# A change to a kernel

A Trainium2 kernel in raw Bass. Each change is traced through the code before it is run; then its result is given, and at the end why.

## The inputs

From the reference program:

~~~python
D_MODEL = 1024
BATCH = 1
SEQ = 512
DEPTH = 1
N_MEM = 256
CONV_CH = D_MODEL
CONV_WIDTH = 31
N_HEADS = 8
HEAD_DIM = D_MODEL // N_HEADS
ATTN_W = N_HEADS * HEAD_DIM
IDX_HEADS = 8
IDX_DIM = 64
TOPK_MAX = 256
Q_BLOCK = 128
X_HEADS = 4
X_HEAD_DIM = 128
X_W = X_HEADS * X_HEAD_DIM
D_FF = 4 * D_MODEL
EPS = 1e-6
IN_SIZES = (CONV_CH, CONV_CH, ATTN_W, ATTN_W, ATTN_W, IDX_HEADS * IDX_DIM, IDX_DIM, IDX_HEADS, D_MODEL, D_MODEL)
IN_WIDTH = sum(IN_SIZES)
ML_HEADS = 4
ML_QK = 64
ML_V = 128
ML_CONV = 4
ML_CHUNK = 64
MLA_HEADS = 8
MLA_NOPE = 64
MLA_ROPE = 32
MLA_V = 64
MLA_Q_RANK = 256
MLA_KV_RANK = 128
ROPE_THETA = 10000.0
D_FF_2 = 4 * D_MODEL
ML_WIDTH = ML_HEADS * ML_V
MLA_WIDTH = MLA_HEADS * MLA_V
MIX_WIDTH = ML_WIDTH + MLA_WIDTH
QK_COLS = 2 * ML_HEADS * ML_QK
GATE_COLS = 2 * ML_HEADS
IN_WIDTH_2 = QK_COLS + 2 * ML_WIDTH + GATE_COLS + MLA_Q_RANK + MLA_KV_RANK + MLA_ROPE
_drawn_inputs = setup_inputs
def setup_inputs(seed=0):
    out = dict(first_inputs(seed))
    for name, value in second_inputs(seed + 1).items():
        if name != "x":
            out[name + "_2"] = value
    return out
def setup_inputs(seed=0):
    import zlib
    import numpy as np
    out = dict(_drawn_inputs(seed))
    spreads = {}
    factors = {'norm_mix_g': 3.359,
     'b_gate': 8.0,
     'conv_ln_g': 5.128,
     'conv_ln_b': 5.342,
     'norm_x_g': 8.0,
     'norm_mem_g': 8.0,
     'conv_b_2': 15.195,
     'q_norm_2': 7.379,
     'kv_norm_2': 2.695,
     'norm_ffn_g': 4.187,
     'ml_head_norm_2': 7.511}
    for name, (base, spread) in spreads.items():
        noise = np.random.default_rng([zlib.crc32(name.encode()), seed]).standard_normal(out[name].shape)
        drawn = base * np.exp(spread * noise) if base else spread * noise
        out[name] = jnp.asarray(drawn.astype(out[name].dtype))
    for name, factor in factors.items():
        out[name] = (out[name] * factor).astype(out[name].dtype)
    return out
~~~

## The kernel

This version passes the check below. Parts that the changes do not touch are left out, as marked.

~~~python
from contextlib import ExitStack
import numpy as np
import concourse.bass as bass
from concourse import mybir
ALU = mybir.AluOpType
ACT = mybir.ActivationFunctionType
AX = mybir.AxisListType
F32 = mybir.dt.float32
F32R = mybir.dt.float32r
I32 = mybir.dt.int32
P = 128
D = 1024
KB = D // P
T = 512
TB = T // P
# ... lines 16 to 18 left out
TAPS = 31
PAD = TAPS - 1
HEADS = 8
IDX_HEADS = 8
IDX_DIM = 64
TOPK = 128
XH = 4
ML_HEADS = 4
# ... lines 27 to 29 left out
MLA_HEADS = 8
NOPE = 64
ROPE = 32
MLA_V = 64
FF_GROUPS = 4
RING = 4
AHEAD = 3
# ... lines 37 to 39 left out
TAKEN = -3.4e38
# ... lines 41 to 44 left out
CH = {}
_n = 0
for _name, _count in STAGES:
    CH[_name] = _n
# ... lines 49 to 70 left out
CONSTS = [("ident", P), ("ones", P), ("bias", T), ("maskT", P), ("misc", 8)]
# ... lines 72 to 76 left out
NCONST = _n
# ... lines 78 to 81 left out
PI_MID = float(np.float32(np.floor((TWO_PI - PI_HI) * 2.0 ** 21) / 2.0 ** 21))
PI_LO = float(np.float32(TWO_PI - PI_HI - PI_MID))
ROUND = 12582912.0
SEMAPHORES = """
angles centred cn_hi_done cn_ready cn_scaled conv_done convact_ready cq_squared f_hi f_ready f_sq
floors_done gains_ready gate_step gated gates_done gates_turned gcols_done hg_hi hg_ready ki_split
# ... lines 88 to 94 stand in the diff
ssq_added ssqg_added start_hi start_ready start_scaled stat_ready stat_root tap_done topk_done topk_step
uq_out vm_rows wi_copied wi_turned x2_done x2_gained y_pool y_scaled y_written rows_done
"""
CO_BESIDE = 3
ML_EVERY, ML_START = 7, 3
ML_END = ML_EVERY * (ML_HEADS - 1) + ML_START + 13
# ... lines 101 to 107 left out
LN_ADD_AT, LN_MEAN_AT, LN_VAR_AT, LN_SCALE_AT, LN_SILU_AT, LN_SPLIT_AT = 2, 4, 9, 12, 16, 17
# ... lines 109 to 115 left out
def program(nc, stream, xT, memT, cols_in, consts_in, pos_in, out):
    with ExitStack() as ctx:
        def sem(name):
            return ctx.enter_context(nc.semaphore(name))
        def at(name, shape, offset, dt=F32):
            return nc.alloc_sbuf_tensor_at(name, shape, dt, offset=offset)
        W0, A0, B0, C0 = 2048, 34816, 67584, 101376
# ... lines 123 to 130 left out
        c_hi = at("c_hi", [P, KB, T], C0, F32R)
        c_lo = at("c_lo", [P, KB, T], C0 + 16384, F32R)
# ... lines 133 to 143 left out
        bias = at("bias", [P, TB, T], BIAS0)
        kxT = at("kxT", [P, XH, M], KX0)
        vx = at("vx", [P, MB, XH * P], KX0 + 4096)
        probs = at("probs", [P, 2, T], TMP0 + 4096)
        probsT = at("probsT", [P, 2, T], TMP0 + 8192)
        cols = at("cols", [P, NCOLS], CON0)
        consts = at("consts", [P, NCONST], CON0 + 1792)
        small0 = CON0 + 1792 + NCONST * 4
        top8 = at("top8", [P, 3, 8], small0)
        wiT = at("wiT", [P, TB, IDX_HEADS], small0 + 96)
# ... lines 154 to 160 stand in the diff
        fcols = at("fcols", [P, TB, ML_HEADS], small0 + 2656)
        mcol = at("mcol", [P, 4, TB], small0 + 2720)
        ncol = at("ncol", [P, TB], small0 + 2784)
        spread = at("spread", [P, TB, P], TMP0 + 8192)
        x_raw = at("x_raw", [P, KB, T], G0)
        xu_hi = at("xu_hi", [P, KB, T], C0, F32R)
        xu_lo = at("xu_lo", [P, KB, T], C0 + 16384, F32R)
# ... lines 168 to 173 left out
        product = at("product", [P, PRODUCTS, T], C0 + 20480)
        qi_parts = at("qi_parts", [P, IDX_HEADS, T], C0, F32R)
        ki_hi = at("ki_hi", [P, T], C0 + 16384, F32R)
        ki_lo = at("ki_lo", [P, T], C0 + 18432, F32R)
        wi_rows = at("wi_rows", [P, T], C0 + 26624)
        relu = at("relu", [P, 2, T], TMP0)
        score = bias
        ln_rstd = at("ln_rstd", [P, T], small0 + 480)
        ln_sq = at("ln_sq", [P, KB, T], B0)
        qxT = at("qxT", [P, XH, T], G0)
        xo_hi = at("xo_hi", [P, XH, T], C0, F32R)
        xo_lo = at("xo_lo", [P, XH, T], C0 + 16384, F32R)
# ... lines 186 to 197 left out
        q_ml = [at(f"q_ml{h}", [P, T], o) for h, o in enumerate((G0, G0 + 4128, G0 + 2080, G0 + 6208))]
        v_ml = at("v_ml", [P, TB, ML_HEADS * ML_V], G0 + 16448)
        v_mla = [at(f"v_mla{i}", [P, TB // 2, MLA_HEADS * MLA_V], o) for i, o in enumerate((B0 + 22528, G0 + 24640))]
        qh = at("qh", [P, MLA_HEADS, T], BIAS0)
        kh = at("kh", [P, MLA_HEADS, T], C0)
# ... lines 203 to 213 left out
        ml_square = at("ml_square", [P, T], B0 + 20480)
        ml_spread = at("ml_spread", [P, TB, P], C0 + 24576)
        hml = at("hml", [P, 2, T], QK0 + 4096)
        mix_hi = [a_hi[:, k, :] for k in range(KB)]
        mix_lo = [a_lo[:, k, :] for k in range(KB)]
        for k, hi, lo in ((4, B0 + 28672, B0 + 30720), (0, B0 + 2048, B0 + 4096), (5, C0 + 26624, C0 + 28672),
# ... lines 220 to 225 stand in the diff
        def col(name, i=0, n=1, p0=0, p1=P):
            return cols[p0:p1, COL[name] + i:COL[name] + i + n]
        def con(name, n, i=0, p0=0, p1=P):
            return consts[p0:p1, CON[name] + i:CON[name] + i + n]
        ident = con("ident", P)
        ones = con("ones", P)
        eps = con("misc", 1, EPS_COL)
        ps = [ctx.enter_context(nc.psum_tensor(f"bank{i}", [P, 512], F32)) for i in range(8)]
# ... lines 234 to 237 left out
        chunk_done = sem("chunk_done")
# ... lines 239 to 246 left out
        sems = {n: sem(n) for n in SEMAPHORES.split()}
# ... lines 248 to 250 left out
        DSA_G, X_G, MLA_G = 0, HEADS, HEADS + XH
        def keys_of(G, qb):
            return M if X_G <= G < MLA_G else (qb + 1) * P
        def scale_of(G):
            if G < MLA_G:
                return float(P) ** -0.5
            return float(NOPE + ROPE) ** -0.5
        def bias_of(G, qb):
            n = keys_of(G, qb)
            if G < X_G and qb > 0:
                return bias[:, qb, 0:n]
            if G < X_G or G >= MLA_G:
                return con("bias", n, T - n)
            return con("bias", n, 0)
# ... lines 265 to 277 stand in the diff
        def _(sp):
            for j, pieces in enumerate(((0, 1), (2,), (3,), ())):
                sp.dma_start(w_raw[:, j, :], stream[j]).then_inc(raw_landed[j], 16)
                for i in pieces:
                    sp.dma_start(x_raw[:, 2 * i:2 * i + 2, :], xT[:, 2 * i:2 * i + 2, :]).then_inc(x_landed[i], 16)
            sp.dma_start(consts[:, :], consts_in).then_inc(consts_landed, 16)
            sp.dma_start(mem_raw[:, :, :], memT).then_inc(mem_landed, 16)
            with sp.Fori(1, CHUNKS // RING) as i:
                for j in range(RING):
                    sp.wait_ge(chunk_done, RING * i + j - (RING - 1))
# ... lines 288 to 298 left out
        def _(pool):
            nc.gpsimd.memset(conv_in[:, :, 0:PAD], 0.0).then_inc(sems["pad_zeroed"], 1)
            def remainder(c, j):
                pool.wait_ge(w_hi_done, c + 1)
                nc.gpsimd.tensor_tensor(w_lo[:, j, :], w_raw[:, j, :], w_hi[:, j, :].bitcast(F32),
                                        ALU.subtract).then_inc(w_lo_done, 1)
# ... lines 305 to 328 left out
            after = CH["ATT"] + AHEAD
# ... lines 330 to 335 left out
            pool.wait_ge(sems["pv_done"], 4 * MLA_G)
# ... lines 337 to 356 left out
            def ml_lo(h):
                pool.wait_ge(sems["ml_hi"], h + 1)
                if h == 1:
                    pool.wait_ge(sems["rope_done"], MLA_HEADS)
# ... lines 361 to 387 left out
        def _(pe):
            def mm(o, l, r, start=True, stop=True):
                return nc.tensor.matmul(o, l, r, start=start, stop=stop)
# ... lines 391 to 399 left out
            def chunk(c, slot, o, bank, hi, lo, width=T, ready=None, base=0, first=None, ks=range(KB)):
# ... lines 401 to 409 left out
                if ks[-1] == KB - 1:
                    m.then_inc(chunk_done, 1)
# ... lines 412 to 422 left out
            def token_major(c0, o0, blocks, hi, lo, ready=None, base=0, beside=None):
                for t in range(RING):
# ... lines 425 to 443 left out
                    m.then_inc(chunk_done, 1)
# ... lines 445 to 450 left out
            def token_scales(squares, src, n, part=None, last=None):
                if part in (None, 0):
# ... lines 453 to 455 left out
                    for tb in range(TB):
                        b = slice(tb * P, (tb + 1) * P)
                        m = mm(ps[STAT][:, tb:tb + 1], src[:, b], ones[:, 0:1], True, last is None)
                        if last is not None:
                            m = mm(ps[STAT][:, tb:tb + 1], last[1][:, b], ones[:, 0:1], False, True)
                    m.then_inc(sems["stat_ready"], 1)
                if part in (None, 1):
                    pe.wait_ge(sems["spread_done"], n)
                    for tb in range(TB):
                        m = mm(ps[5][:, tb * P:(tb + 1) * P], ones, spread[:, tb, :])
                    m.then_inc(sems["scales_ready"], 1)
            def attend(G0, n_heads, score, value, hook=None):
                n_units = 4 * n_heads
                def scores(n):
                    U, G, qb = 4 * G0 + n, G0 + n // 4, n % 4
                    if U >= 2:
                        pe.wait_ge(sems["p_ready"], U - 1)
                    score(G, qb, ps[4 + U % 2][:, 0:keys_of(G, qb)]).then_inc(sems["s_ready"], 1)
                def turn(n):
# ... lines 475 to 481 stand in the diff
                    m.then_inc(sems["pT_ready"], 1)
                def values_out(n):
                    U, G, qb = 4 * G0 + n, G0 + n // 4, n % 4
                    pe.wait_ge(sems["pT_copied"], U + 1)
                    if qb == 0 and G > 0:
                        pe.wait_ge(sems["o_ready"], G)
                    nk = keys_of(G, qb) // P
                    for kb in range(nk):
                        m = mm(out_of(G)[0][:, qb * P:(qb + 1) * P], value(G, kb),
                               probsT[:, U % 2, kb * P:(kb + 1) * P], kb == 0, kb == nk - 1)
                    m.then_inc(sems["pv_done"], 1)
                scores(0)
                scores(1)
                for n in range(n_units):
                    if n + 2 < n_units:
                        scores(n + 2)
                    if hook is not None:
                        hook(n)
                    turn(n)
                    if n >= 1:
                        values_out(n - 1)
                values_out(n_units - 1)
# ... lines 504 to 510 left out
            token_major(CH["V"], O["V"], TB, xu_hi, xu_lo, sems["start_ready"], 0, x_scales(0, 3))
# ... lines 512 to 532 left out
            def mem_values(t, b):
# ... lines 534 to 547 left out
                elif b == MB - 1:
                    m.then_inc(chunk_done, 1)
            for n in range(3 * IDX_HEADS):
# ... lines 551 to 559 left out
                mm(o, qi_parts[r, h, b], ki_lo[r, keys], False, True).then_inc(sems["logits_ready"], 1)
# ... lines 561 to 581 left out
            def dsa_hook(n):
# ... lines 583 to 589 left out
                if n in (LN_MEAN_AT, LN_VAR_AT):
                    pe.wait_ge(sems["ln_added"], (KB - 1) * (1 if n == LN_MEAN_AT else 2))
                    mm(ps[3][:, :], ones, ln_rstd[:, :]).then_inc(sems["ln_sum"], 1)
# ... lines 593 to 601 left out
            stage("AO", KB, c_hi, c_lo, ready=sems["o_ready"])
# ... lines 603 to 623 left out
            for j in range(XH):
                c = CH["OX"] + j
                pe.wait_ge(w_lo_done, c + 1)
                for r in range(2):
                    o = O["OX"] + 2 * j + r
                    bank_free(o)
                    for k in range(XH):
                        if j == 0 and r == 0:
                            pe.wait_ge(sems["o_ready"], X_G + k + 1)
# ... lines 633 to 635 left out
                    if r == 0:
                        m.then_inc(sems["ox_first"], 1)
                m.then_inc(chunk_done, 1)
            def feed_forward(name, s, hset, norm):
                c0, o0 = CH[name], O[name]
                def ff_chunk(g, j, ready=None, base=0, ks=range(KB)):
                    hi, lo = (a_hi, a_lo) if j < KB else (b_hi, b_lo)
# ... lines 643 to 671 left out
            for t in range(2):
# ... lines 673 to 685 left out
                m.then_inc(chunk_done, 1)
# ... lines 687 to 695 left out
            for j in range(TB):
# ... lines 697 to 701 left out
                m.then_inc(chunk_done if j == TB - 1 else sems["kv_values_done"], 1)
# ... lines 703 to 712 left out
            def values_step(tb, k):
# ... lines 714 to 724 left out
                if tb == TB - 1 and k % 2 == 1:
                    m.then_inc(chunk_done, 1)
# ... lines 727 to 742 left out
            def ml_step(h, st):
# ... lines 744 to 759 left out
                if 4 <= st < 4 + TB:
# ... lines 761 to 770 left out
                    for qb in range(jb, TB):
                        m = mm(dn[:, qb:qb + 1], part[:, (qb - jb) * P:(qb - jb + 1) * P], ones[:, 0:1],
                               jb == 0 and qb == 0, jb == TB - 1)
                    m.then_inc(sems["ml_out"], 1)
                if st == 8:
                    pe.wait_ge(sems["ml_sq"], h + 1)
                    pe.wait_ge(sems["ml_den"], h + 1)
                    for tb in range(TB):
                        m = mm(dn[:, TB + tb:TB + tb + 1], ml_square[:, tb * P:(tb + 1) * P], ones[:, 0:1])
                    m.then_inc(sems["ml_sum"], 1)
                if st == 10:
                    pe.wait_ge(sems["ml_spread"], h + 1)
                    for tb in range(TB):
                        m = mm(dn[:, tb * P:(tb + 1) * P], ones, ml_spread[:, tb, :])
                    m.then_inc(sems["ml_scale"], 1)
            def ml_hook(n):
                if n == GATES_AT:
                    turn_gates()
                beside(n)
                for h in range(ML_HEADS):
                    ml_step(h, n - ML_START - ML_EVERY * h)
            def mla_score(G, qb, o):
                h = G - MLA_G
                if qb == 0:
                    pe.wait_ge(sems["rope_done"], h + 1)
# ... lines 796 to 803 stand in the diff
                if i == 0:
                    pe.wait_ge(w_lo_done, c + 1)
# ... lines 806 to 812 stand in the diff
                    pe.wait_ge(sems["ml_ready"], k + 1)
                elif j == 0:
                    pe.wait_ge(sems["o_ready"], MLA_G + 2 * (k - ML_HEADS) + 2)
                m = three(wo_bank(j)[:, :], w_slot(w_hi, c % RING, k), w_slot(w_lo, c % RING, k),
                          mix_hi[k], mix_lo[k], i == 0, i == KB - 1)
                if i == KB - 1:
                    m.then_inc(chunk_done, 1)
            for n in range(4 * MLA_HEADS, ML_END):
                ml_hook(n)
                for u in range(3 * (n - 4 * MLA_HEADS), 3 * (n - 4 * MLA_HEADS) + 3):
                    if u < 12:
                        wo_step(u // 6, u % 6)
# ... lines 825 to 828 left out
            def norm_pre_mlp(k):
                pe.wait_ge(sems["res_sq"], 4 * KB + k + 1)
                mm(ps[STAT][:, :], ones, sq[:, k % 2, :], k == 0, k == KB - 1).then_inc(sems["post_summed"], 1)
# ... lines 832 to 835 left out
        def _(act):
            A = nc.scalar
            rounded = [0]
            def round_chunk(c, slot, turn):
                act.wait_ge(raw_landed[slot], 16 * turn)
                if not isinstance(c, int) or c >= RING:
                    act.wait_ge(chunk_done, c - (RING - 1))
                A.copy(w_hi[:, slot, :], w_raw[:, slot, :]).then_inc(w_hi_done, 1)
# ... lines 844 to 848 left out
            def root(n, dst, bank, scale, width=T, sums=None):
# ... lines 850 to 853 left out
                A.activation(dst, ps[bank][:, 0:width], ACT.Sqrt, bias=eps, scale=scale).then_inc(sems["stat_root"], 1)
            def empty(c, o, dst, rows=slice(0, P), width=T, row_block=None):
                if row_block is None:
                    act.wait_ge(chunk_done, c + 1)
                else:
                    act.wait_ge(sems["rows_done"], row_block + 1)
                A.copy(dst, ps[o % RING][rows, 0:width]).then_inc(evac_act, 1)
            def attend(G0, n_heads, hook=None, after=None):
                n_units = 4 * n_heads
                def exps(n):
                    U, G, qb = 4 * G0 + n, G0 + n // 4, n % 4
                    act.wait_ge(sems["s_masked"], U + 1)
                    if U >= 2:
                        act.wait_ge(sems["pT_ready"], U - 1)
                    r = slice(0, keys_of(G, qb))
                    A.activation(probs[:, U % 2, r], ps[4 + U % 2][:, r], ACT.Exp, bias=negmax[:, U % 2:U % 2 + 1],
                                 scale=-1.0, accum_out=rowsum[:, U % 2:U % 2 + 1]).then_inc(sems["p_ready"], 1)
                def turned(n):
                    U, G, qb = 4 * G0 + n, G0 + n // 4, n % 4
                    act.wait_ge(sems["pT_ready"], U + 1)
                    if U >= 2:
                        act.wait_ge(sems["pv_done"], U - 1)
                    r = slice(0, keys_of(G, qb))
                    A.copy(probsT[:, U % 2, r], turned_bank(U)[:, r]).then_inc(sems["pT_copied"], 1)
# ... lines 878 to 885 stand in the diff
                for n in range(n_units):
                    if hook is not None:
                        hook(n)
                    turned(n)
                    if n + 2 < n_units:
                        exps(n + 2)
                    if n % 4 == 0 and n >= 4:
                        out_hi(G0 + n // 4 - 1)
                    if after is not None:
                        after(n)
                out_hi(G0 + n_heads - 1)
# ... lines 897 to 899 left out
            for i in range(RING):
                act.wait_ge(x_landed[i], 16)
                for k in (2 * i, 2 * i + 1):
                    A.activation(xu_hi[:, k, :], x_raw[:, k, :], ACT.Copy, scale=col("norm_mix_g", k)
# ... lines 904 to 912 left out
            def values_out(half):
                for b in range(TB):
                    if b < TB - 1:
                        act.wait_ge(sems["rows_done"], half * (TB - 1) + b + 1)
                    else:
                        act.wait_ge(chunk_done, CH["V"] + 4 * half + 4)
                    if half == 0 and b == 0:
                        act.wait_ge(sems["rstd_ready"], 1)
                    A.activation(values[:, b, half * T:(half + 1) * T], ps[(O["V"] + 4 * half + b) % RING][:, :], ACT.Copy,
                                 scale=ncol[:, b:b + 1]).then_inc(evac_act, 1)
            values_out(0)
            round_to(CH["V"] + 4)
            for k in range(KB):
                act.wait_ge(sems["start_scaled"], k + 1)
                A.copy(a_hi[:, k, :], x_raw[:, k, :]).then_inc(sems["start_hi"], 1)
# ... lines 928 to 938 left out
            for j in range(4):
                round_to(CH["QI"] + j)
                act.wait_ge(chunk_done, CH["QI"] + j + 1)
                bank = ps[(O["QI"] + j) % RING]
                A.copy(qi_parts[low, 2 * j, :], bank[low, :])
                A.copy(qi_parts[high, 2 * j + 1, :], bank[high, :]).then_inc(evac_act, 1)
            round_to(CH["KI"])
            act.wait_ge(chunk_done, CH["KI"] + 1)
# ... lines 947 to 951 left out
            for n in range(3 * IDX_HEADS):
# ... lines 953 to 956 left out
                A.activation(relu[:, n % 2, 0:(qb + 1) * P], ps[6 + n % 2][:, 0:(qb + 1) * P], ACT.Relu,
                             scale=float(IDX_DIM) ** -0.5).then_inc(sems["relu_ready"], 1)
# ... lines 959 to 968 left out
            def make_products(i):
                if not 0 <= i < len(TAPS_AT):
                    return
                if i == 0:
                    for j in range(POOL_BLOCKS):
                        act.wait_ge(sems["pool_gated"], j + 1)
                        A.activation(conv_io[:, j, :], conv_in[:, j, 0:T], ACT.Identity, bias=col("conv_b", j),
                                     scale=col("conv_w", j * TAPS)).then_inc(sems["products"], 1)
                for _ in range(TAPS_AT[i]):
# ... lines 978 to 981 left out
                    A.activation(product[:, n % PRODUCTS, :], conv_in[:, j, k:k + T], ACT.Copy,
                                 scale=col("conv_w", j * TAPS + k)).then_inc(sems["products"], 1)
                    made[0] += 1
            for j in range(16):
                c, o = CH["C"] + j, O["C"] + j
                round_to(c)
                act.wait_ge(chunk_done, c + 1)
                if j % 2 == 0:
                    A.activation(conv_io[:, j // 2, :], ps[o % RING][:, :], ACT.Sigmoid).then_inc(evac_act, 1)
                else:
                    A.copy(conv_in[:, j // 2, PAD:PAD + T], ps[o % RING][:, :]).then_inc(evac_act, 1)
                make_products(j - TAPS_FROM)
            for j in range(16):
                c, o = CH["G"] + j, O["G"] + j
                round_to(c)
                act.wait_ge(chunk_done, c + 1)
                gate = (gate_c if j < KB else gate_a)[:, j % KB, :]
                A.activation(gate, ps[o % RING][:, :], ACT.Sigmoid, bias=col("b_gate", j)).then_inc(evac_act, 1)
                make_products(16 + j - TAPS_FROM)
            def empty_qk(n):
                c = CH["ATT"] + n
                round_to(c)
                act.wait_ge(chunk_done, c + 1)
                dst = (qT if n % 2 == 0 else kT)[:, (n // 2) % 2, :]
                A.copy(dst, ps[n % 2][:, :]).then_inc(evac_act, 1)
            def dsa_hook(n):
# ... lines 1008 to 1027 left out
                if 0 <= n - LN_SPLIT_AT < KB:
                    k = n - LN_SPLIT_AT
                    act.wait_ge(sems["ln_silu"], k + 1)
                    A.copy(b_hi[:, k, :], conv_io[:, k, :]).then_inc(sems["ln_hi"], 1)
# ... lines 1032 to 1034 left out
            act.wait_ge(sems["pv_done"], 4 * X_G)
# ... lines 1036 to 1041 left out
                A.copy(a_hi[:, j, :], gate_c[:, j, :]).then_inc(sems["mix_hi"], 1)
# ... lines 1043 to 1072 left out
            def ff_group(name, s, g, last=None, beside=None):
                c0, o0 = CH[name], O[name]
                for j in range(2 * KB):
# ... lines 1076 to 1083 left out
                    if j < KB:
# ... lines 1085 to 1091 left out
                        A.copy(b_hi[:, j, :], ff_f[:, j % 2, :]).then_inc(sems["f_hi"], 1)
# ... lines 1093 to 1100 left out
            act.wait_ge(sems["pv_done"], 4 * MLA_G)
# ... lines 1102 to 1115 left out
            A.activation(sq[:, 0, :], sq[:, 0, :], ACT.Sqrt, bias=eps).then_inc(sems["stat_root"], 1)
# ... lines 1117 to 1125 left out
            A.copy(gt[g4, 1, :], krT[32:32 + ML_HEADS, :]).then_inc(sems["gate_step"], 1)
# ... lines 1127 to 1130 left out
            A.activation(gt[g4, 2, :], gt[g4, 2, :], ACT.Exp, scale=-1.0).then_inc(sems["gate_step"], 1)
# ... lines 1132 to 1134 left out
            A.copy(rot[NOPE:NOPE + ROPE, 1, :], krT[96:128, :]).then_inc(sems["kr_moved"], 1)
# ... lines 1136 to 1139 left out
            for i in range(3):
                act.wait_ge(sems["cn_scaled"], i + 1)
                A.copy(cn_hi[:, i, :], cq[:, i, :]).then_inc(sems["cn_hi_done"], 1)
            round_to(CH["QK"] + 2)
            round_to(CH["QK"] + 3)
            def open_gate(j):
                act.wait_ge(evac_dve, (O["OA"] if j == 0 else O["OM"] + j - 1) + 1 - DVE_FROM)
                A.activation(ogate[:, j, :], ogate[:, j, :], ACT.Sigmoid).then_inc(sems["o_gated"], 1)
            for t in range(2):
# ... lines 1149 to 1151 left out
                A.copy(qh[0:NOPE, 4 * t + 1, :], ps[(o + 2) % RING][NOPE:2 * NOPE, :]).then_inc(sems["q_moved"], 1)
                act.wait_ge(chunk_done, c + 1)
                A.copy(qh[0:NOPE, 4 * t + 3, :], ps[(o + 3) % RING][NOPE:2 * NOPE, :]).then_inc(sems["q_moved"], 1)
# ... lines 1155 to 1160 left out
                for i in range(4):
                    A.copy(qh[rr, 4 * t + i, :], qrot[ROPE * i:ROPE * (i + 1), t, :]).then_inc(sems["q_roped"], 1)
# ... lines 1163 to 1166 left out
            def ml_step(h, st):
                if st == 0:
# ... lines 1169 to 1171 left out
                    A.copy(mrow[:, :], ps[3][:, :]).then_inc(sems["ml_mrow"], 1)
                if 2 <= st < 2 + TB:
# ... lines 1174 to 1180 left out
                    if jb < TB - 1:
                        m = A.activation(decay[:, u % 2, P:T - jb * P], mrow[:, (jb + 1) * P:T], ACT.Exp,
                                         bias=g, scale=-1.0)
                    m.then_inc(sems["ml_decay"], 1)
                if st == 7:
                    act.wait_ge(sems["ml_out"], 4 * (h + 1))
                    if h >= 1:
                        act.wait_ge(sems["ml_sum"], h)
                    A.activation(ml_square[:, :], ps[0][:, :], ACT.Square).then_inc(sems["ml_sq"], 1)
                if st == 8:
                    act.wait_ge(sems["ml_var"], h + 1)
                    A.activation(mcol[:, 3, :], mcol[:, 2, :], ACT.Sqrt).then_inc(sems["ml_root"], 1)
                if st == 11:
                    act.wait_ge(sems["ml_gated"], h + 1)
                    if h == 2:
                        act.wait_ge(chunk_done, CH["WO"])
                    A.copy(mix_hi[h], hml[:, h % 2, :]).then_inc(sems["ml_hi"], 1)
            cast_at = {9: CH["VM"] + 2, 10: CH["VM"] + 3, 11: CH["OM"], 16: CH["OM"] + 1, 22: CH["OM"] + 2, 28: CH["WO"]}
            def ml_hook(n):
                if n == GATES_AT + 1:
                    act.wait_ge(sems["gcols_done"], 1)
                    A.activation(fcols[:, :, :], gcols[:, 1, :, :], ACT.Exp, scale=-1.0).then_inc(sems["floors_done"], 1)
                if n in cast_at:
                    round_to(cast_at[n])
                for h in range(ML_HEADS):
                    ml_step(h, n - ML_START - ML_EVERY * h)
                for i, j in enumerate(SILU_AT.get(n, ())):
                    act.wait_ge(sems["ml_conv"], ML_TAPS * (len(SILU_AT[4]) * (n > 4) + i + 1))
                    if j >= 2:
                        A.activation(qk_ml[:, j, :], qk_ml[:, j, :], ACT.Silu).then_inc(sems["qk_silu"], 1)
                        continue
                    act.wait_ge(sems["q_zeroed"], 2 * (j + 1))
                    for e in range(2):
                        r = slice(ML_QK * e, ML_QK * e + ML_QK)
# ... lines 1215 to 1221 stand in the diff
                round_to(CH["WO"] + j)
                if j < KB - 1:
                    residual(3, None, j, None, None, (evac_dve, O["WO"] + j + 1 - DVE_FROM), src=mixed)
                else:
                    act.wait_ge(chunk_done, CH["WO"] + j + 1)
                    act.wait_ge(sems["ssq_added"], 4 * KB - 2)
                    A.activation(sq[:, j % 2, :], ps[(O["WO"] + j) % RING][:, :], ACT.Square).then_inc(sems["res_sq"], 1)
# ... lines 1229 to 1237 left out
        def _(dve):
# ... lines 1239 to 1241 left out
            def inverse(n, t):
                dve.wait_ge(sems["stat_root"], n + 1)
                V.reciprocal(t, t).then_inc(sems["rstd_ready"], 1)
# ... lines 1245 to 1253 left out
            def out_lo(G):
                o, hi, lo = out_of(G)
                dve.wait_ge(sems["o_hi"], G + 1)
                V.tensor_tensor(lo, o, hi.bitcast(F32), ALU.subtract).then_inc(sems["o_ready"], 1)
            def attend(G0, n_heads, hook=None):
                n_units = 4 * n_heads
                def mask(n):
                    U, G, qb = 4 * G0 + n, G0 + n // 4, n % 4
                    b = U % 2
                    dve.wait_ge(sems["s_ready"], U + 1)
                    if U >= 2:
                        dve.wait_ge(sems["p_ready"], U - 1)
                    r = slice(0, keys_of(G, qb))
                    o = ps[4 + b][:, r]
                    V.tensor_tensor_reduce(o, o, bias_of(G, qb), -scale_of(G), -TAKEN,
                                           ALU.add, ALU.min, negmax[:, b:b + 1]).then_inc(sems["s_masked"], 1)
                def normalise(n):
                    U, G, qb = 4 * G0 + n, G0 + n // 4, n % 4
                    b = U % 2
                    dve.wait_ge(sems["p_ready"], U + 1)
                    p = probs[:, b, 0:keys_of(G, qb)]
                    V.reciprocal(rowinv[:, b:b + 1], rowsum[:, b:b + 1]).then_inc(sems["p_inv"], 1)
                    dve.wait_ge(sems["p_inv"], U + 1)
                    V.tensor_scalar(p, p, rowinv[:, b:b + 1], None, ALU.mult).then_inc(sems["p_scaled"], 1)
                mask(0)
                mask(1)
                for n in range(n_units):
                    normalise(n)
                    if n + 2 < n_units:
                        mask(n + 2)
                    if hook is not None:
                        hook(n)
                    if n % 4 == 0 and n >= 4:
                        out_lo(G0 + n // 4 - 1)
                out_lo(G0 + n_heads - 1)
# ... lines 1289 to 1292 left out
            def add_start(k):
# ... lines 1294 to 1296 left out
                V.tensor_tensor(x_sq[:, 0, :], x_sq[:, 0, :], x_sq[:, k, :], ALU.add).then_inc(sems["squares_added"], 1)
# ... lines 1298 to 1358 left out
            for qb in range(1, TB):
                dve.wait_ge(sems["score_added"], 3 * IDX_HEADS)
                s = score[:, qb, qb * P:(qb + 1) * P]
                V.tensor_tensor(s, s, con("bias", P, T - P), ALU.add).then_inc(sems["score_masked"], 1)
            steps = 0
            dve.wait_ge(sems["score_masked"], TB - 1)
            for _ in range(TOPK // 8):
# ... lines 1366 to 1370 left out
                for b in range(1, TB):
                    dve.wait_ge(sems["topk_step"], steps - 2)
                    s = score[:, b, 0:(b + 1) * P]
                    V.match_replace(s, top8[:, b - 1, :], s, TAKEN).then_inc(sems["topk_step"], 1)
# ... lines 1375 to 1406 left out
            def dsa_hook(n):
# ... lines 1408 to 1441 left out
                if n in (LN_VAR_AT + 1, LN_VAR_AT + 2):
                    dve.wait_ge(sems["ln_root"], 1)
                    half = ln_rstd[:, (n - LN_VAR_AT - 1) * (T // 2):(n - LN_VAR_AT) * (T // 2)]
# ... lines 1445 to 1465 left out
                dve.wait_ge(sems["mix_hi"], j + 1)
# ... lines 1467 to 1504 left out
                    dve.wait_ge(sems["ox_first"], j // 2 + 1)
# ... lines 1506 to 1583 left out
            V.tensor_tensor(sq[:, 0, :], rstd[:, :], rstd[:, :], ALU.mult).then_inc(sems["norm2"], 1)
            dve.wait_ge(sems["norm2"], 1)
# ... lines 1586 to 1607 left out
            def qk_conv(j):
                dve.wait_ge(evac_dve, O["QK"] + j + 1 - DVE_FROM)
                for k in range(ML_TAPS):
# ... lines 1611 to 1614 left out
                    else:
                        dve.wait_ge(sems["ml_conv"], taps[0])
                        V.scalar_tensor_tensor(out=qk_ml[:, j, :], in0=x, scalar=w, in1=qk_ml[:, j, :],
                                               op0=ALU.mult, op1=ALU.add).then_inc(sems["ml_conv"], 1)
# ... lines 1619 to 1651 left out
            for t in range(2):
# ... lines 1653 to 1659 left out
                V.tensor_tensor(qrot[:, t, :], rot[:, 0, :], rot[:, 1, :], ALU.add).then_inc(sems["rope_q"], 1)
# ... lines 1661 to 1667 left out
            for j in range(TB):
                if j < TB - 1:
                    dve.wait_ge(sems["kv_values_done"], j + 1)
                else:
                    dve.wait_ge(chunk_done, CH["UKV"] + 1)
                V.tensor_copy(v_mla[j // 2][:, j % 2, :], ps_of(O["UKV"] + 4 + j)).then_inc(evac_dve, 1)
            chained(V.tensor_tensor(gt[g4, 0, :], gt[g4, 0, :], gt[g4, 3, :], ALU.subtract))
            chained(V.tensor_tensor_scan(gt[g4, 4, :], gt[g4, 5, :], gt[g4, 0, :], 0.0, ALU.add, ALU.max))
            V.tensor_tensor(gt[g4, 3, :], gt[g4, 3, :], gt[g4, 4, :], ALU.add).then_inc(sems["gates_done"], 1)
            def gate_out(j, bank):
                V.tensor_tensor(ogate[:, j, :], bank, rt[:, :], ALU.mult).then_inc(evac_dve, 1)
            dve.wait_ge(chunk_done, CH["OA"] + 1)
            gate_out(0, ps_of(O["OA"]))
            def beside_out(i):
                bank = ps[BESIDE_BANK][:, :]
                if i < TB:
                    if i < TB - 1:
                        dve.wait_ge(sems["vm_rows"], i + 1)
                    else:
                        dve.wait_ge(chunk_done, CH["VM"] + TB)
                    dve.wait_ge(sems["rt_cols"], 1)
                    V.tensor_scalar(v_ml[:, i, :], bank, rtcol[:, i:i + 1], None, ALU.mult).then_inc(evac_dve, 1)
                else:
                    dve.wait_ge(chunk_done, CH["OM"] + i - TB + 1)
                    gate_out(i - TB + 1, bank)
            def ml_step(h, st):
# ... lines 1694 to 1723 left out
                if st == 8:
                    dve.wait_ge(sems["ml_sq"], h + 1)
                    dve.wait_ge(sems["o_gated"], h + 1)
# ... lines 1727 to 1730 left out
                    dve.wait_ge(sems["ml_sum"], h + 1)
                    dve.wait_ge(sems["ml_den"], h + 1)
                    V.scalar_tensor_tensor(out=mcol[:, 2, :], in0=ps[1][:, TB:2 * TB], scalar=1.0 / ML_V,
                                           in1=mcol[:, 1, :], op0=ALU.mult, op1=ALU.add).then_inc(sems["ml_var"], 1)
                if st == 9:
                    dve.wait_ge(sems["ml_root"], h + 1)
                    V.reciprocal(mcol[:, 3, :], mcol[:, 3, :]).then_inc(sems["ml_inv"], 1)
                    dve.wait_ge(sems["ml_inv"], h + 1)
                    spread_columns(mcol[:, 3, :], ml_spread, sems["ml_spread"])
                if st == 10:
                    dve.wait_ge(sems["ml_scale"], h + 1)
                    dve.wait_ge(sems["ml_num"], h + 1)
                    V.tensor_tensor(hm, hm, ps[1][:, :], ALU.mult).then_inc(sems["ml_gated"], 1)
            def ml_hook(n):
                for h in range(ML_HEADS):
                    ml_step(h, n - ML_START - ML_EVERY * h)
                for h in KEYS_AT.get(n, ()):
                    V.tensor_copy(kh[rr, h, :], krT[rr, :]).then_inc(sems["rope_done"], 1)
                if n in CONV_AT:
                    qk_conv(CONV_AT[n])
                    if CONV_AT[n] >= 2:
                        dve.wait_ge(sems["ml_conv"], taps[0])
                        for e in range(2):
                            V.memset(q_ml[2 * (CONV_AT[n] - 2) + e][ML_QK * (1 - e):ML_QK * (2 - e), :], 0.0
                                     ).then_inc(sems["q_zeroed"], 1)
                if n == GATES_AT:
                    dve.wait_ge(sems["gates_turned"], 1)
                    V.tensor_copy(gcols[:, :, :, :],
                                  ps[3][:, 0:2 * TB * ML_HEADS].rearrange("p (i t h) -> p i t h", i=2, t=TB)
# ... lines 1760 to 1766 stand in the diff
                dve.wait_ge(chunk_done, CH["WO"] + j + 1)
                if j == KB - 1:
                    dve.wait_ge(sems["res_sq"], 4 * KB)
                V.tensor_copy(mixed[:, j, :], wo_bank(j)[:, :]).then_inc(evac_dve, 1)
                add_square(3, j)
            token_scales(8, 2)
            for j in range(KB):
                V.scalar_tensor_tensor(out=mixed[:, j, :], in0=mixed[:, j, :], scalar=col("norm_post_mix_2", j),
                                       in1=ps[5][:, :], op0=ALU.mult, op1=ALU.mult).then_inc(sems["post_scaled"], 1)
                if j == 0:
                    dve.wait_ge(sems["x2_done"], KB)
                    dve.wait_ge(sems["post_scaled"], 1)
                    V.tensor_tensor(res[:, 0, :], res[:, 0, :], mixed[:, 0, :], ALU.add).then_inc(sems["post_first"], 1)
# ... lines 1780 to 1785 left out
            def add_last(j):
                if j not in POOL_ADDS:
                    dve.wait_ge(sems["y_scaled"], j + 1)
                    V.tensor_tensor(y_out[:, j, :], ffy[:, j, :], res[:, j, :], ALU.add).then_inc(sems["y_written"], 1)
# ... lines 1790 to 1923 left out
~~~

## The check

Each version is built for the chip and then run in the instruction-level simulator with its race detector on. The run must end, and the outputs must be finite and agree with the reference within bounds. A version can fail by a data race, a semaphore race, a deadlock, NaN or inf, wrong values, a read of memory that it has not written, or a refusal by the build. The simulator fills memory that was never written with NaN and refuses most reads of bytes that still belong to an earlier tile.

## Change 1, to the kernel above

~~~diff
--- before.py
+++ after.py
@@ -88,7 +88,7 @@
 kr_moved kv_keys_done kv_odd kv_values_done late_landed ln_added ln_hi ln_inv ln_root ln_scaled ln_silu ln_squared
 ln_sum logits_ready mean2 mem_added mem_scaled mem_squared mix_added mix_hi mix_ready ml_conv ml_decay
 ml_den ml_diag ml_floor ml_gated ml_hi ml_inv ml_mrow ml_num ml_out ml_ready ml_root ml_rows ml_s ml_sT
-ml_scale ml_spread ml_sq ml_sum ml_var norm2 o_gated o_hi o_ready ox_first pT_copied pT_ready p_inv
+ml_scale ml_spread ml_sq ml_sum ml_var norm2 o_gated o_hi o_ready o_scaled o_turned ox_first pT_copied pT_ready p_inv
 p_ready p_scaled pad_zeroed q_zeroed qk_rows_zeroed pool_added pool_gated post_added post_first post_scaled post_summed products pv_done q_moved q_roped qi_split qk_pad
 qk_silu relu_ready res_sq res_sqg rope_done rope_q rope_step row_step rstd_ready rt_cols rt_done
 rt_turned s_masked s_ready scales_ready score_added score_masked sines spread_done squares squares_added
@@ -154,7 +154,7 @@
         rowmax = at("rowmax", [P, 2], small0 + 224)
         negmax = at("negmax", [P, 2], small0 + 256)
         rowsum = at("rowsum", [P, 2], small0 + 288)
-        rowinv = at("rowinv", [P, 2], small0 + 320)
+        rowinv = at("rowinv", [P, 4], small0 + 320)
         g2g = at("g2g", [P, KB], small0 + 352)
         rtcol = at("rtcol", [P, TB], small0 + 448)
         gcols = at("gcols", [P, 2, TB, ML_HEADS], small0 + 2528)
@@ -220,6 +220,7 @@
                           (6, C0 + 30720, B0 + 10240), (1, G0 + 28736, B0 + 26624)):
             mix_hi[k] = at(f"mix_hi{k}", [P, T], hi, F32R)[:, :]
             mix_lo[k] = at(f"mix_lo{k}", [P, T], lo, F32R)[:, :]
+        o_rows = [at(f"o_rows{p}", [P, TB, P], o) for p, o in enumerate((C0 + 26624, C0, C0 + 4096, C0 + 8192))]
         mixed = at("mixed", [P, KB, T], C0)
         ffy = at("ffy", [P, KB, T], C0 + 16384)
         y_out = at("y_out", [P, KB, T], G0)
@@ -265,13 +266,18 @@
         def out_of(G):
             if G < X_G:
                 return ps[2][:, :], c_hi[:, G, :], c_lo[:, G, :]
-            if G < MLA_G:
-                return ps[2][:, :], xo_hi[:, G - X_G, :], xo_lo[:, G - X_G, :]
-            h = G - MLA_G
-            r = slice(MLA_V * (h % 2), MLA_V * (h % 2) + MLA_V)
-            return ps[2][r, :], mix_hi[ML_HEADS + h // 2][r, :], mix_lo[ML_HEADS + h // 2][r, :]
+            return ps[2][:, :], xo_hi[:, G - X_G, :], xo_lo[:, G - X_G, :]
         def turned_bank(U):
-            return ps[6 + U % 2] if U < 4 * MLA_G else ps[6]
+            return ps[6 + U % 2]
+        def head_rows(n):
+            c = n % 4 * P + MLA_V * (n // 4 % 2)
+            return slice(c, c + MLA_V)
+        def pair_cols(p, half):
+            c = T // 2 * (half if p == MLA_HEADS // 2 - 1 else 1)
+            return slice(c, c + T // 2)
+        def pair_out(p, half):
+            r = slice(T // 2 * half, T // 2 * half + T // 2)
+            return mix_hi[ML_HEADS + p][:, r], mix_lo[ML_HEADS + p][:, r]
         def wo_bank(j):
             return ps[(BESIDE_BANK, 6)[j] if j < 2 else (O["WO"] + j) % RING]
         @block.sync
@@ -475,7 +481,7 @@
                     U, G, qb = 4 * G0 + n, G0 + n // 4, n % 4
                     pe.wait_ge(sems["p_scaled"], U + 1)
                     if U >= 2:
-                        pe.wait_ge(sems["pT_copied"], U - 1 if U < 4 * MLA_G else U)
+                        pe.wait_ge(sems["pT_copied"], U - 1)
                     for kb in range(keys_of(G, qb) // P):
                         r = slice(kb * P, (kb + 1) * P)
                         m = nc.tensor.transpose(turned_bank(U)[:, r], probs[:, U % 2, r], ident)
@@ -796,8 +802,54 @@
                     pe.wait_ge(sems["q_roped"], h + 1)
                 return mm(o, qh[:, h, qb * P:(qb + 1) * P], kh[:, h, 0:(qb + 1) * P])
             pe.wait_ge(sems["qk_rows_zeroed"], 2)
-            attend(MLA_G, MLA_HEADS, mla_score,
-                   lambda G, kb: v_mla[kb // 2][:, kb % 2, (G - MLA_G) * MLA_V:(G - MLA_G + 1) * MLA_V], ml_hook)
+            U0 = 4 * MLA_G
+            def latent_scores(n):
+                pe.wait_ge(sems["p_ready"], U0 + n - 1)
+                mla_score(MLA_G + n // 4, n % 4, ps[4 + n % 2][:, 0:(n % 4 + 1) * P]).then_inc(sems["s_ready"], 1)
+            def latent_turn(n):
+                pe.wait_ge(sems["p_ready"], U0 + n + 1)
+                pe.wait_ge(sems["pT_copied"], U0 + n)
+                if n >= 8 and n % 8 == 2:
+                    pe.wait_ge(sems["o_ready"], MLA_G + 2 * (n // 8))
+                for kb in range(n % 4 + 1):
+                    r = slice(kb * P, (kb + 1) * P)
+                    m = nc.tensor.transpose(ps[6][:, r], probs[:, n % 2, r], ident)
+                m.then_inc(sems["pT_ready"], 1)
+            def latent_values(n):
+                h, nk = n // 4, n % 4 + 1
+                pe.wait_ge(sems["pT_copied"], U0 + n + 1)
+                if n == 0:
+                    pe.wait_ge(sems["o_ready"], MLA_G)
+                elif n >= 8:
+                    pe.wait_ge(sems["o_scaled"], n - 7)
+                for kb in range(nk):
+                    m = mm(ps[2][:, head_rows(n)], probsT[:, n % 2, kb * P:(kb + 1) * P],
+                           v_mla[kb // 2][:, kb % 2, h * MLA_V:(h + 1) * MLA_V], kb == 0, kb == nk - 1)
+                m.then_inc(sems["pv_done"], 1)
+            def pair_turn(p, half):
+                pe.wait_ge(sems["o_scaled"], 8 * p + 6 + 2 * half)
+                if half == 1:
+                    pe.wait_ge(sems["o_ready"], MLA_G + 2 * p + 1)
+                if p == MLA_HEADS // 2 - 1:
+                    pe.wait_ge(sems["pT_copied"], U0 + 4 * MLA_HEADS)
+                for i in range(2):
+                    c = pair_cols(p, half).start + i * P
+                    m = nc.tensor.transpose(ps[6][:, c:c + P], o_rows[p][:, 2 * half + i, :], ident)
+                m.then_inc(sems["o_turned"], 1)
+            latent_scores(0)
+            latent_scores(1)
+            for n in range(4 * MLA_HEADS):
+                if n + 2 < 4 * MLA_HEADS:
+                    latent_scores(n + 2)
+                ml_hook(n)
+                latent_turn(n)
+                if n >= 1:
+                    latent_values(n - 1)
+                if n >= 8 and n % 8 < 2:
+                    pair_turn(n // 8 - 1, n % 8)
+            latent_values(4 * MLA_HEADS - 1)
+            for half in range(2):
+                pair_turn(MLA_HEADS // 2 - 1, half)
             order = (4, 5, 6, 0, 1, 2, 7, 3)
             def wo_step(j, i):
                 c, o, k = CH["WO"] + j, O["WO"] + j, order[i]
@@ -806,7 +858,7 @@
                     if j == 0:
                         pe.wait_ge(evac_dve, O["WO"] - DVE_FROM)
                     elif j == 1:
-                        pe.wait_ge(sems["pT_copied"], 4 * (MLA_G + MLA_HEADS))
+                        pe.wait_ge(sems["o_ready"], MLA_G + MLA_HEADS)
                     else:
                         bank_free(o)
                 if j == 0 and k < ML_HEADS:
@@ -878,8 +930,6 @@
                 def out_hi(G):
                     o, hi, _ = out_of(G)
                     act.wait_ge(sems["pv_done"], 4 * (G + 1))
-                    if G == MLA_G + MLA_HEADS - 2:
-                        act.wait_ge(chunk_done, CH["WO"])
                     A.copy(hi, o).then_inc(sems["o_hi"], 1)
                 exps(0)
                 exps(1)
@@ -1215,7 +1265,35 @@
                         A.activation(q_ml[2 * j + e][r, :], qk_ml[r, j, :], ACT.Silu).then_inc(sems["qk_silu"], 1)
                 if BESIDE_DONE.get(n - 1, 0) >= TB:
                     open_gate(BESIDE_DONE[n - 1] - TB + 1)
-            attend(MLA_G, MLA_HEADS, after=ml_hook)
+            U0 = 4 * MLA_G
+            def latent_exps(n):
+                act.wait_ge(sems["s_masked"], U0 + n + 1)
+                act.wait_ge(sems["pT_ready"], U0 + n - 1)
+                act.wait_ge(sems["p_inv"], U0 + n - 1)
+                r = slice(0, (n % 4 + 1) * P)
+                A.activation(probs[:, n % 2, r], ps[4 + n % 2][:, r], ACT.Exp, bias=negmax[:, n % 2:n % 2 + 1],
+                             scale=-1.0, accum_out=rowsum[:, n % 2:n % 2 + 1]).then_inc(sems["p_ready"], 1)
+            def latent_turned(n):
+                act.wait_ge(sems["pT_ready"], U0 + n + 1)
+                act.wait_ge(sems["pv_done"], U0 + n - 1)
+                r = slice(0, (n % 4 + 1) * P)
+                A.copy(probsT[:, n % 2, r], ps[6][:, r]).then_inc(sems["pT_copied"], 1)
+            def pair_hi(p, half):
+                act.wait_ge(sems["o_turned"], 2 * p + half + 1)
+                if p == MLA_HEADS // 2 - 1 and half == 0:
+                    act.wait_ge(chunk_done, CH["WO"])
+                A.copy(pair_out(p, half)[0], ps[6][:, pair_cols(p, half)]).then_inc(sems["o_hi"], 1)
+            latent_exps(0)
+            latent_exps(1)
+            for n in range(4 * MLA_HEADS):
+                latent_turned(n)
+                if n + 2 < 4 * MLA_HEADS:
+                    latent_exps(n + 2)
+                if n >= 8 and n % 8 < 2:
+                    pair_hi(n // 8 - 1, n % 8)
+                ml_hook(n)
+            for half in range(2):
+                pair_hi(MLA_HEADS // 2 - 1, half)
             for n in range(4 * MLA_HEADS, ML_END):
                 ml_hook(n)
             for j in range(KB):
@@ -1760,7 +1838,42 @@
                                   ).then_inc(sems["gcols_done"], 1)
                 if n in BESIDE_DONE:
                     beside_out(BESIDE_DONE[n])
-            attend(MLA_G, MLA_HEADS, ml_hook)
+            U0 = 4 * MLA_G
+            def latent_mask(n):
+                dve.wait_ge(sems["s_ready"], U0 + n + 1)
+                dve.wait_ge(sems["p_ready"], U0 + n - 1)
+                o = ps[4 + n % 2][:, 0:(n % 4 + 1) * P]
+                V.tensor_tensor_reduce(o, o, bias_of(MLA_G + n // 4, n % 4), -scale_of(MLA_G), -TAKEN,
+                                       ALU.add, ALU.min, negmax[:, n % 2:n % 2 + 1]).then_inc(sems["s_masked"], 1)
+            def latent_inverse(n):
+                dve.wait_ge(sems["p_ready"], U0 + n + 1)
+                b = slice(n % 4, n % 4 + 1)
+                V.reciprocal(rowinv[:, b], rowsum[:, n % 2:n % 2 + 1]).then_inc(sems["p_inv"], 1)
+            def latent_scaled(n):
+                dve.wait_ge(sems["p_inv"], U0 + n + 1)
+                dve.wait_ge(sems["pv_done"], U0 + n + 1)
+                e = MLA_V * (n // 4 % 2)
+                V.tensor_scalar(o_rows[n // 8][:, n % 4, e:e + MLA_V], ps[2][:, head_rows(n)],
+                                rowinv[:, n % 4:n % 4 + 1], None, ALU.mult).then_inc(sems["o_scaled"], 1)
+            def pair_lo(p, half):
+                dve.wait_ge(sems["o_hi"], MLA_G + 2 * p + half + 1)
+                hi, lo = pair_out(p, half)
+                V.tensor_tensor(lo, ps[6][:, pair_cols(p, half)], hi.bitcast(F32), ALU.subtract
+                                ).then_inc(sems["o_ready"], 1)
+            latent_mask(0)
+            latent_mask(1)
+            for n in range(4 * MLA_HEADS):
+                latent_inverse(n)
+                if n + 2 < 4 * MLA_HEADS:
+                    latent_mask(n + 2)
+                ml_hook(n)
+                if n >= 1:
+                    latent_scaled(n - 1)
+                if n >= 8 and n % 8 < 2:
+                    pair_lo(n // 8 - 1, n % 8)
+            latent_scaled(4 * MLA_HEADS - 1)
+            for half in range(2):
+                pair_lo(MLA_HEADS // 2 - 1, half)
             for n in range(4 * MLA_HEADS, ML_END):
                 ml_hook(n)
             for j in range(KB):
~~~

### Trace

1. Hunks in order.
   - Semaphores: `o_scaled` and `o_turned` are added.
   - `rowinv` grows from [P, 2] to [P, 4] at small0+320.
   - `o_rows`: four [P, 4, 128] buffers at C0+26624, C0, C0+4096 and C0+8192.
   - `out_of` loses its MLA case. `turned_bank`, `head_rows`, `pair_cols` and `pair_out` are changed or added.
   - The `turn` wait is simplified.
   - PE: MLA values become [q, 64] blocks in bank 2, and pairs are turned in bank 6.
   - `wo_step` j == 1 now waits on `o_ready`.
   - ACT: the special case in `out_hi` is removed; `latent_exps`, `latent_turned` and `pair_hi` are added.
   - DVE: `latent_mask`, `latent_inverse`, `latent_scaled` and `pair_lo` are added.

2. Space. `rowinv` takes 16 bytes, 320 to 336, and `g2g` starts at 352, so it fits. Each `o_rows` is 4·128·4 = 2048 bytes per partition. Numbers 1, 2 and 3 cover `kh` heads 0, 2 and 4 (2048 bytes a head). Pair 1 writes from n=8, while head 0's last score is n=3. Pair 2 writes from n=16, against head 2's last score at n=11. Pair 3 writes from n=24, against n=19. DVE writes after `pv_done`, and PE matmuls complete in program order, so those score reads are over.

3. `o_rows[0]` shares C0+26624 with `mix_hi[5]`, which belongs to pair 1. PE reads `o_rows[0]` for `o_turned` 1 and 2, and `pair_hi(1, 0)` waits for 3. That order holds. `ml_spread` ends at C0+26624 exactly. Which older buffer lies there at n=0 stands in left-out lines; nothing printed shows a clash.

4. Shapes. `mm(ps[2][:, head_rows(n)], probsT block, v_mla block)` gives [128 q, 64]. The per-query `rowinv` is then a per-partition scalar, so normalising after the product is valid. Transposing `o_rows[p][:, 2*half+i, :]` gives channels by queries, with the even head in rows 0–63 and the odd head in 64–127, as the old layout had. Each accumulation group in bank 2 is issued whole before the next one starts, so a later `first_mm` clears bits but not finished data.

5. Counts. `pair_turn(p, half)` waits `o_scaled` ≥ 8p+6+2·half. For p=0 that is 6 and 8: block 1 of head 1 is n=5, the sixth increment, and block 3 is n=7, the eighth. `o_hi` and `o_ready` gain two per pair, eight in all, which fits `MLA_G + 2 * (k - ML_HEADS) + 2`. The last pair ends at MLA_G+8, which `wo_step` j == 1 asks for. `latent_values(8)` waits `o_scaled` ≥ 1, which frees the columns of n=0.

6. Removed waits. `p_scaled` no longer precedes the transposes because probabilities stay unscaled; `p_ready` replaces it. `rowsum` reuse is held by `act.wait_ge(sems["p_inv"], U0 + n - 1)`: `exps(2)` needs `inverse(0)`. `negmax` reuse is held by the `p_ready` wait in `latent_mask`. The CH["WO"] wait moves to `pair_hi(3, 0)`, before `a_hi` slot 7 is written.

7. Can the loops lock? At n=8, PE's `pair_turn(0, 0)` needs `latent_scaled(5)`, which is DVE trip 6. ACT's `pair_hi(0, 0)` follows it, and then DVE's `pair_lo(0, 0)`. At n=9, `pair_turn(0, 1)` needs `scaled(7)` and that `pair_lo`, both in DVE trip 8. At n=10, `latent_turn` needs `o_ready` MLA_G+2, from DVE trip 9. DVE's trips need only `latent_scores(n+2)` and `latent_values(n-1)`, which PE issues by trip n. No cycle appears in the printed lines. The tail for pair 3 runs before every engine's `ml_hook(32)`.

8. Does anything order PE against DVE on bank 2? `latent_scaled(0)` waits `pv_done` ≥ U0+1 and reads columns 0–63 of bank 2. PE's `latent_values(1)` waits only `pT_copied` ≥ U0+2, with no `o_scaled` wait while n < 8, and writes columns 128–191 of the same bank across all four quadrants. The bytes are disjoint, but the bank and quadrants are not. From n ≥ 8 the wait trails by eight units, so the same pair stays open through the loop: `latent_values(12)` needs `o_scaled` 5, while `latent_scaled(11)` may be reading.

9. Bank 6 is shared the same way. At n=8 PE runs `latent_turn(8)` (columns 0–127), `latent_values(7)`, then `pair_turn(0, 0)` into columns 256–511. ACT's `latent_turned(8)` reads columns 0–127 after `pT_ready`. `pair_turn(0, 0)` has no `pT_copied` wait covering that copy. At n=9 `latent_turn(9)` writes columns 0–255 while `pair_hi(0, 0)` or `pair_lo(0, 0)` may read 256–511; the `o_ready` wait comes only at n % 8 == 2. The helper `pair_cols` separates columns only.

10. Is disjoint-column sharing permitted? The Trainium skill's PSUM page says two engines on one bank and 32-partition quadrant at once raise `PSUM_COLLISION` even at disjoint columns, that the hardware does not arbitrate, and that guards belong on bank × quadrant. The older lines keep that discipline. PE waits `ml_den` before writing `dn[:, TB + tb]`, although DVE's `ps[1][:, TB:2*TB]` use sits beside other columns. DVE also waits `res_sq` 4·KB before copying a bank that ACT only reads. The replaced MLA code gave bank 2 back through `o_ready` before each new head. The new loop drops that exclusion for both banks.

11. The remaining operands are legal. `pair_lo` has one PSUM input and one SBUF input. `latent_scaled` has one PSUM tensor input and writes SBUF. The multiply waits `p_inv` for its scalar.

12. Weighing. Byte-level order, counts, values and progress all close. The opening fault is step 8: from n=1, nothing orders PE's write of bank 2 against DVE's read of it, on the same quadrants. Bank 6 repeats it from n=8. Residual doubt is whether the detector works on banks or on bytes; on bytes alone the version would pass. The forecast is a PSUM bank conflict, first on bank 2 between `latent_values(1)` and `latent_scaled(0)`.

Verdict before the run: it fails with a data race (chance of passing: 42 in 100).

### Result

The version failed with a data race.

~~~text
PsumBankConflict: PSUM bank conflict (core 0): DVE READ(bank2) and the earlier PE WRITE(bank2) both use PSUM bank 2, partitions 0-31, and nothing orders them: the earlier instruction is PE instruction #4594 and engine DVE is only synchronized with PE instructions through #4582.
Prior Instruction I-4610 :  PE Matmult out=[dt.float32@bank2_set+128:[[512, 128], [1, 64]]] in=[dt.float32@v_mla0_126_set+512:[[1024, 128], [1, 64]], dt.float32@probsT_73_set+640:[[1024, 128], [1, 128]]] start_tensor_calc=False stop_tensor_calc=True tile_size=(128, 128) tile_position=(0, 0)  update:S[pv_done]++1
Current Instruction I-11579 : DVE TensorScalarPtr wait:S[pv_done]>=49 out=[dt.float32@o_rows0_154_set:[[512, 128], [1, 64]]] in=[dt.float32@bank2_set:[[512, 128], [1, 64]], dt.float32@rowinv_81_set:[[4, 128], [1, 1]]] op0=AluOpType.mult reverse0=False op1=AluOpType.bypass reverse1=False apply_transpose=False is_tensor_scalar_addr=False is_scalar_tensor_tensor=False is_tensor_tensor_scan=False negate_second_output=False  update:S[o_scaled]++1
~~~

## Trying a fix

Steps 8 and 9 found it. `pv_done>=49` is `latent_scaled(0)` (U0 = 48); the `bank2_set+128` matmul I-4610, PE #4594, is `latent_values(1)`, outside DVE's horizon #4582. Both banks need turn-taking: `o_scaled` for bank 2, `pT_copied` and `o_ready` for bank 6.

~~~diff
--- before.py
+++ after.py
@@ -810,6 +810,6 @@
                 pe.wait_ge(sems["p_ready"], U0 + n + 1)
                 pe.wait_ge(sems["pT_copied"], U0 + n)
-                if n >= 8 and n % 8 == 2:
-                    pe.wait_ge(sems["o_ready"], MLA_G + 2 * (n // 8))
+                if n >= 8 and n % 8 in (1, 2):
+                    pe.wait_ge(sems["o_ready"], MLA_G + 2 * (n // 8 - 1) + n % 8)
                 for kb in range(n % 4 + 1):
                     r = slice(kb * P, (kb + 1) * P)
@@ -821,6 +821,6 @@
                 if n == 0:
                     pe.wait_ge(sems["o_ready"], MLA_G)
-                elif n >= 8:
-                    pe.wait_ge(sems["o_scaled"], n - 7)
+                else:
+                    pe.wait_ge(sems["o_scaled"], n)
                 for kb in range(nk):
                     m = mm(ps[2][:, head_rows(n)], probsT[:, n % 2, kb * P:(kb + 1) * P],
@@ -831,6 +831,5 @@
                 if half == 1:
                     pe.wait_ge(sems["o_ready"], MLA_G + 2 * p + 1)
-                if p == MLA_HEADS // 2 - 1:
-                    pe.wait_ge(sems["pT_copied"], U0 + 4 * MLA_HEADS)
+                pe.wait_ge(sems["pT_copied"], U0 + min(8 * p + 9 + half, 4 * MLA_HEADS))
                 for i in range(2):
                     c = pair_cols(p, half).start + i * P
~~~

Each bank 2 write now follows the previous scaled read, from DVE's preceding trip. In bank 6 a pair's turn follows the current probability copy, and the next turn follows `pair_lo`. No printed wait closes a cycle, and the last pair's `min` gives 32. Risks: a hook in left-out lines relying on looser progress, and whatever older buffer shares `o_rows[0]` at C0+26624 at n=0, which the first fault may have hidden. Chance of passing: 77 in 100.

The patched version passed the check.

The run confirms that the patched lines together satisfy the check, progress and values included; the patched version was not run on a chip. The `o_scaled` wait cures the bank 2 fault by ordering each write after the previous read. It gives up PE's run-ahead there, which was at most three unread units: through `pT_copied`, `latent_values(n)` already followed `latent_mask(n)`, which DVE issues after `latent_scaled(n - 4)`. The two bank 6 hunks were not tested alone, and the failing run shows no bank 6 conflict, so their need rests on the printed waits.

## Why change 1 failed

The deciding rule is the Trainium skill's PSUM rule, enforced here by the check: guard by bank × quadrant, not by address.

Before the change, `values_out` waited `o_ready` before each new head wrote bank 2, and the bank was read only once the whole head was in it. Bank 6 was held by `turn`'s wait on `pT_copied`, which for these heads let no turn start before the previous copy. `latent_turn` keeps that wait; `pair_turn` has none before the last pair.

On hardware an overlap of `latent_values(1)`'s write with `latent_scaled(0)`'s read could give wrong outputs. The skill reports `PSUM_COLLISION` even for disjoint columns, with colliding readers mostly getting wrong data. The chip was not run.

The trace in hindsight. Step 8 decided it. Step 7 is false in "DVE's trips need only `latent_scores(n+2)` and `latent_values(n-1)`": `latent_inverse` also waits `p_ready`, and `pair_lo` waits `o_hi`, both from ACT. Its no-cycle result still holds: the patched version only adds waits or makes them stricter, and it ran to its end. The `ml_den` example in step 10 rests on left-out lines, since its increment is not printed. The DVE read that it names covers the same column range that PE writes there, and it waits `ml_sum` for that write, so it is no example of separate columns.

The failing run settles step 12's doubt: between two engines in PSUM the checker goes by bank and quadrant, not bytes. Step 9's fault, bank 6 from n = 8, agrees with the printed waits, but no run shows it.

To carry over. When a change spreads one PSUM bank's columns over several units, look for waits that order each engine's access to that bank and quadrant before or after every other engine's access there; separate columns do not replace them.
